# Output projection: the RMS sum of squares moved from a VectorE reduction into an accumulating TensorE matmul

A Trainium2 kernel in raw Bass, reviewed for correctness before it was run.

## The reference

~~~python
import math
import jax, jax.numpy as jnp
from jax import lax
import numpy as np
D_MODEL = 1024
BATCH = 1
SEQ = 2048
DEPTH = 1
DEC_BATCH = 8
DEC_SEQ = 1
PAST_LEN = 1024
PAGE_SIZE = 128
DN_HEADS = 4
DN_DK = 128
DN_DV = 128
CONV_W = 4
CHUNK = 64
AT_HEADS = 8
AT_HD = 64
DIL_PAIRS = ((128, 1), (512, 4), (2048, 16))
WIN_MAX = max(w for w, _ in DIL_PAIRS)
BAND_BLK = 128
NUM_BUCKETS = 32
MAX_DIST = 2048
FFN_HIDDEN = -(-8 * D_MODEL // (3 * 256)) * 256
PLE_DIM = 256
RMS_EPS = 1e-6
DN_QK = DN_HEADS * DN_DK
DN_V = DN_HEADS * DN_DV
CONV_CH = 2 * DN_QK + DN_V
AT_W = AT_HEADS * AT_HD
MIX_W = DN_V + AT_W
IN_SPLITS = (CONV_CH, CONV_CH + DN_V, CONV_CH + DN_V + DN_HEADS, CONV_CH + DN_V + 2 * DN_HEADS,
             CONV_CH + DN_V + 2 * DN_HEADS + AT_W, CONV_CH + DN_V + 2 * DN_HEADS + 2 * AT_W)
IN_COLS = CONV_CH + DN_V + 2 * DN_HEADS + 3 * AT_W
kernel_name = 'hybrid_gated_delta_dilated_swa_step'
def rmsnorm(x, g):
    xf = x.astype(jnp.float32)
    y = xf * lax.rsqrt(jnp.mean(xf * xf, axis=-1, keepdims=True) + RMS_EPS)
    return (y * g.astype(jnp.float32)).astype(x.dtype)
def l2norm(x):
    xf = x.astype(jnp.float32)
    return xf * lax.rsqrt(jnp.sum(xf * xf, axis=-1, keepdims=True) + 1e-6)
def t5_bucket(n):
    max_exact = NUM_BUCKETS // 2
    n = np.asarray(n)
    large = max_exact + (np.log(np.maximum(n, 1) / max_exact) / math.log(MAX_DIST / max_exact)
                         * (NUM_BUCKETS - max_exact)).astype(np.int32)
    large = np.minimum(large, NUM_BUCKETS - 1)
    return np.where(n < max_exact, n, large).astype(np.int32)
def pair_bias(rel_bias, d, nw):
    return rel_bias[t5_bucket(np.arange(nw) * d)].T.astype(jnp.float32)
def short_conv(u, ctx, w):
    t = u.shape[1]
    ucat = jnp.concatenate([ctx.astype(u.dtype), u], axis=1)
    out = ucat[:, 0:t] * w[0]
    for i in range(1, CONV_W):
        out = out + ucat[:, i:i + t] * w[i]
    return out, ucat[:, -(CONV_W - 1):]
def gated_delta_chunked(q, k, v, beta, g):
    q, k, v = (t.astype(jnp.float32) for t in (q, k, v))
    B, S, H, DK = q.shape
    DV = v.shape[-1]
    N = S // CHUNK
    def chunks(t):
        return jnp.moveaxis(t.reshape(B, N, CHUNK, H, -1), 3, 2)
    qc, kc, vc = chunks(q), chunks(k), chunks(v)
    bc = jnp.moveaxis(beta.reshape(B, N, CHUNK, H), 3, 2)
    gc = jnp.cumsum(jnp.moveaxis(g.reshape(B, N, CHUNK, H), 3, 2), axis=-1)
    incl = np.tril(np.ones((CHUNK, CHUNK), bool))
    strict = np.tril(np.ones((CHUNK, CHUNK), bool), -1)
    decay = jnp.exp(jnp.where(incl, gc[..., :, None] - gc[..., None, :], -jnp.inf))
    kb = kc * bc[..., None]
    lower = jnp.where(strict, jnp.einsum('bnhid,bnhjd->bnhij', kb, kc) * decay, 0.0)
    a_mat = lower + jnp.eye(CHUNK, dtype=jnp.float32)
    u = lax.linalg.triangular_solve(a_mat, vc * bc[..., None], left_side=True, lower=True)
    w = lax.linalg.triangular_solve(a_mat, kb * jnp.exp(gc)[..., None], left_side=True, lower=True)
    intra = jnp.where(incl, jnp.einsum('bnhid,bnhjd->bnhij', qc, kc) * decay, 0.0)
    q_dec = qc * jnp.exp(gc)[..., None]
    k_dec = kc * jnp.exp(gc[..., -1:] - gc)[..., None]
    g_last = jnp.exp(gc[..., -1])
    def step(state, xs):
        u_i, w_i, q_i, k_i, a_i, gl_i = xs
        v_new = u_i - jnp.einsum('bhcd,bhde->bhce', w_i, state)
        o_i = jnp.einsum('bhcd,bhde->bhce', q_i, state) + jnp.einsum('bhij,bhje->bhie', a_i, v_new)
        state = state * gl_i[..., None, None] + jnp.einsum('bhcd,bhce->bhde', k_i, v_new)
        return state, o_i
    xs = tuple(jnp.moveaxis(t, 1, 0) for t in (u, w, q_dec, k_dec, intra, g_last))
    s_fin, o = lax.scan(step, jnp.zeros((B, H, DK, DV), jnp.float32), xs)
    o = jnp.moveaxis(jnp.moveaxis(o, 0, 1), 2, 3).reshape(B, S, H, DV)
    return o, s_fin
def gated_delta_recurrent(q, k, v, beta, g, state):
    xs = tuple(jnp.moveaxis(t.astype(jnp.float32), 1, 0) for t in (q, k, v, beta, g))
    def step(s, x):
        q_t, k_t, v_t, b_t, g_t = x
        s = s * jnp.exp(g_t)[..., None, None]
        kv = jnp.einsum('bhd,bhde->bhe', k_t, s)
        delta = (v_t - kv) * b_t[..., None]
        s = s + k_t[..., :, None] * delta[..., None, :]
        return s, jnp.einsum('bhd,bhde->bhe', q_t, s)
    s_fin, o = lax.scan(step, state.astype(jnp.float32), xs)
    return jnp.moveaxis(o, 0, 1), s_fin
def merge_by_denominator(outs, lses):
    wts = jax.nn.softmax(jnp.stack(lses, 0), axis=0)
    return jnp.sum(wts[..., None] * jnp.stack(outs, 0), axis=0)
def band_attention_strided(q, k, v, bias, d, nw):
    B, S, H, E = q.shape
    M = S // d
    nb = -(-M // BAND_BLK)
    Mp = nb * BAND_BLK
    def to_blocks(t):
        t = t.reshape(B, M, d, H, E).transpose(0, 2, 1, 3, 4)
        t = jnp.pad(t, ((0, 0), (0, 0), (0, Mp - M), (0, 0), (0, 0)))
        return t.reshape(B, d, nb, BAND_BLK, H, E)
    def with_prev(t):
        prev = jnp.pad(t, ((0, 0), (0, 0), (1, 0), (0, 0), (0, 0), (0, 0)))[:, :, :-1]
        return jnp.concatenate([prev, t], axis=3)
    qb = to_blocks(q)
    kk = with_prev(to_blocks(k))
    vv = with_prev(to_blocks(v))
    rel = BAND_BLK + np.arange(BAND_BLK)[:, None] - np.arange(2 * BAND_BLK)[None, :]
    m_key = (np.arange(nb)[:, None, None] - 1) * BAND_BLK + np.arange(2 * BAND_BLK)[None, None, :]
    valid = (rel >= 0) & (rel < nw) & (m_key >= 0)
    b = bias[:, np.clip(rel, 0, nw - 1)]
    s = jnp.einsum('bdnqhe,bdnkhe->bdnhqk', qb, kk, preferred_element_type=jnp.float32) * (E ** -0.5) + b
    s = jnp.where(valid[:, None], s, -jnp.inf)
    m = jnp.max(s, axis=-1, keepdims=True)
    pr = jnp.exp(s - m)
    den = jnp.sum(pr, axis=-1)
    o = jnp.einsum('bdnhqk,bdnkhe->bdnqhe', pr, vv.astype(jnp.float32)) / jnp.moveaxis(den, -1, -2)[..., None]
    lse = m[..., 0] + jnp.log(den)
    o = o.reshape(B, d, Mp, H, E)[:, :, :M].transpose(0, 2, 1, 3, 4).reshape(B, S, H, E)
    lse = jnp.moveaxis(lse, -1, -2).reshape(B, d, Mp, H)[:, :, :M].transpose(0, 2, 1, 3).reshape(B, S, H)
    return o, lse
def dilated_attention_prompt(q, k, v, rel_bias):
    outs, lses = [], []
    for w, d in DIL_PAIRS:
        nw = w // d + 1
        o, l = band_attention_strided(q, k, v, pair_bias(rel_bias, d, nw), d, nw)
        outs.append(o)
        lses.append(l)
    n_keep = min(WIN_MAX, q.shape[1])
    return merge_by_denominator(outs, lses), k[:, -n_keep:], v[:, -n_keep:]
def dilated_attention_sample(q, k, v, win_k, win_v, rel_bias):
    W = win_k.shape[1]
    T = q.shape[1]
    E = q.shape[-1]
    kc = jnp.concatenate([win_k.astype(k.dtype), k], axis=1)
    vc = jnp.concatenate([win_v.astype(v.dtype), v], axis=1)
    outs, lses = [], []
    for w, d in DIL_PAIRS:
        nw = w // d + 1
        idx = W + np.arange(T)[:, None] - d * np.arange(nw)[None, :]
        valid = idx >= 0
        idx = np.maximum(idx, 0)
        kg = kc[:, idx]
        vg = vc[:, idx]
        s = jnp.einsum('bthe,btjhe->bthj', q, kg, preferred_element_type=jnp.float32) * (E ** -0.5) + pair_bias(rel_bias, d, nw)
        s = jnp.where(valid[:, None, :], s, -jnp.inf)
        m = jnp.max(s, axis=-1, keepdims=True)
        pr = jnp.exp(s - m)
        den = jnp.sum(pr, axis=-1)
        outs.append(jnp.einsum('bthj,btjhe->bthe', pr, vg.astype(jnp.float32)) / den[..., None])
        lses.append(m[..., 0] + jnp.log(den))
    return merge_by_denominator(outs, lses), kc[:, -W:], vc[:, -W:]
def decoder_layer(x, p, state, rel_bias, g_pre_mix, w_in, conv_w, a_log, dt_bias, g_dn_out, w_out, g_post_mix,
                  g_pre_ffn, w_gate_up, w_down, g_post_ffn, w_ple_proj, w_ple_gate, g_ple):
    B, S, _ = x.shape
    h = rmsnorm(x, g_pre_mix)
    proj = h @ w_in
    qkv_dn, z_dn, b_dn, a_dn, q_at, k_at, v_at = jnp.split(proj, IN_SPLITS, axis=-1)
    conv_ctx = jnp.zeros((B, CONV_W - 1, CONV_CH), x.dtype) if state is None else state[0]
    qkv_c, new_conv = short_conv(qkv_dn, conv_ctx, conv_w)
    qkv_c = jax.nn.silu(qkv_c)
    q, k, v = jnp.split(qkv_c, [DN_QK, 2 * DN_QK], axis=-1)
    q = l2norm(q.reshape(B, S, DN_HEADS, DN_DK)) * (DN_DK ** -0.5)
    k = l2norm(k.reshape(B, S, DN_HEADS, DN_DK))
    v = v.reshape(B, S, DN_HEADS, DN_DV)
    beta = jax.nn.sigmoid(b_dn.astype(jnp.float32))
    g = -jnp.exp(a_log.astype(jnp.float32)) * jax.nn.softplus(a_dn.astype(jnp.float32) + dt_bias.astype(jnp.float32))
    if state is None:
        o_dn, new_delta = gated_delta_chunked(q, k, v, beta, g)
    else:
        o_dn, new_delta = gated_delta_recurrent(q, k, v, beta, g, state[1])
    o_dn = rmsnorm(o_dn.astype(x.dtype), g_dn_out) * jax.nn.silu(z_dn.reshape(B, S, DN_HEADS, DN_DV))
    q_at = q_at.reshape(B, S, AT_HEADS, AT_HD)
    k_at = k_at.reshape(B, S, AT_HEADS, AT_HD)
    v_at = v_at.reshape(B, S, AT_HEADS, AT_HD)
    if state is None:
        o_at, new_wk, new_wv = dilated_attention_prompt(q_at, k_at, v_at, rel_bias)
    else:
        o_at, new_wk, new_wv = dilated_attention_sample(q_at, k_at, v_at, state[2], state[3], rel_bias)
    mix = jnp.concatenate([o_dn.reshape(B, S, DN_V), o_at.astype(x.dtype).reshape(B, S, AT_W)], axis=-1) @ w_out
    x = x + rmsnorm(mix, g_post_mix)
    gt, up = jnp.split(rmsnorm(x, g_pre_ffn) @ w_gate_up, 2, axis=-1)
    x = x + rmsnorm((jax.nn.silu(gt) * up) @ w_down, g_post_ffn)
    x = x + rmsnorm(jax.nn.sigmoid(x @ w_ple_gate) * (p.astype(x.dtype) @ w_ple_proj), g_ple)
    return x, new_conv, new_delta, new_wk, new_wv
def setup_inputs(seed: int = 0) -> dict:
    key = jax.random.key(seed)
    ks = jax.random.split(key, 24)
    f32 = jnp.float32
    def nrm(k, shape, s=1.0):
        return jax.random.normal(k, shape, f32) * s
    def gain(k, shape):
        return 1.0 + 0.02 * jax.random.normal(k, shape, f32)
    w_buf = min(WIN_MAX, PAST_LEN)
    dt = jnp.exp(jax.random.uniform(ks[13], (DEPTH, DN_HEADS), f32, math.log(1e-3), math.log(1e-1)))
    return {
        'x_prompt': nrm(ks[0], (BATCH, SEQ, D_MODEL)),
        'x_sample': nrm(ks[1], (DEC_BATCH, DEC_SEQ, D_MODEL)),
        'cache_conv': nrm(ks[2], (DEPTH, DEC_BATCH, CONV_W - 1, CONV_CH)),
        'state_delta': nrm(ks[3], (DEPTH, DEC_BATCH, DN_HEADS, DN_DK, DN_DV), DN_DK ** -0.5),
        'cache_win_k': nrm(ks[4], (DEPTH, DEC_BATCH, w_buf, AT_HEADS, AT_HD)),
        'cache_win_v': nrm(ks[5], (DEPTH, DEC_BATCH, w_buf, AT_HEADS, AT_HD)),
        'p_prompt': nrm(ks[6], (DEPTH, BATCH, SEQ, PLE_DIM)),
        'p_sample': nrm(ks[7], (DEPTH, DEC_BATCH, DEC_SEQ, PLE_DIM)),
        'rel_bias': nrm(ks[8], (NUM_BUCKETS, AT_HEADS), 0.5),
        'g_pre_mix': gain(ks[9], (DEPTH, D_MODEL)),
        'w_in': nrm(ks[10], (DEPTH, D_MODEL, IN_COLS), D_MODEL ** -0.5),
        'conv_w': nrm(ks[11], (DEPTH, CONV_W, CONV_CH), CONV_W ** -0.5),
        'a_log': jnp.log(jax.random.uniform(ks[12], (DEPTH, DN_HEADS), f32, 1.0, 16.0)),
        'dt_bias': dt + jnp.log(-jnp.expm1(-dt)),
        'g_dn_out': gain(ks[14], (DEPTH, DN_DV)),
        'w_out': nrm(ks[15], (DEPTH, MIX_W, D_MODEL), MIX_W ** -0.5),
        'g_post_mix': gain(ks[16], (DEPTH, D_MODEL)),
        'g_pre_ffn': gain(ks[17], (DEPTH, D_MODEL)),
        'w_gate_up': nrm(ks[18], (DEPTH, D_MODEL, 2 * FFN_HIDDEN), D_MODEL ** -0.5),
        'w_down': nrm(ks[19], (DEPTH, FFN_HIDDEN, D_MODEL), FFN_HIDDEN ** -0.5),
        'g_post_ffn': gain(ks[20], (DEPTH, D_MODEL)),
        'w_ple_proj': nrm(ks[21], (DEPTH, PLE_DIM, D_MODEL), PLE_DIM ** -0.5),
        'w_ple_gate': nrm(ks[22], (DEPTH, D_MODEL, D_MODEL), D_MODEL ** -0.5),
        'g_ple': gain(ks[23], (DEPTH, D_MODEL)),
    }
def reference(x_prompt, x_sample, cache_conv, state_delta, cache_win_k, cache_win_v, p_prompt, p_sample,
              rel_bias, g_pre_mix, w_in, conv_w, a_log, dt_bias, g_dn_out, w_out, g_post_mix,
              g_pre_ffn, w_gate_up, w_down, g_post_ffn, w_ple_proj, w_ple_gate, g_ple):
    yp, ys = x_prompt, x_sample
    conv_p, delta_p, wk_p, wv_p = [], [], [], []
    conv_s, delta_s, wk_s, wv_s = [], [], [], []
    for i in range(DEPTH):
        lw = (g_pre_mix[i], w_in[i], conv_w[i], a_log[i], dt_bias[i], g_dn_out[i], w_out[i], g_post_mix[i],
              g_pre_ffn[i], w_gate_up[i], w_down[i], g_post_ffn[i], w_ple_proj[i], w_ple_gate[i], g_ple[i])
        yp, c1, d1, k1, v1 = decoder_layer(yp, p_prompt[i], None, rel_bias, *lw)
        ys, c2, d2, k2, v2 = decoder_layer(
            ys, p_sample[i], (cache_conv[i], state_delta[i], cache_win_k[i], cache_win_v[i]), rel_bias, *lw)
        conv_p.append(c1); delta_p.append(d1); wk_p.append(k1); wv_p.append(v1)
        conv_s.append(c2); delta_s.append(d2); wk_s.append(k2); wv_s.append(v2)
    return (yp, ys, jnp.stack(conv_p), jnp.stack(delta_p), jnp.stack(wk_p), jnp.stack(wv_p),
            jnp.stack(conv_s), jnp.stack(delta_s), jnp.stack(wk_s), jnp.stack(wv_s))
_drawn_inputs = setup_inputs
def setup_inputs(seed=0):
    import zlib
    import numpy as np
    out = dict(_drawn_inputs(seed))
    spreads = {}
    factors = {'g_dn_out': 4.009,
     'g_post_mix': 3.834,
     'g_pre_ffn': 3.762,
     'g_post_ffn': 20.204,
     'g_ple': 25.544}
    for name, (base, spread) in spreads.items():
        noise = np.random.default_rng([zlib.crc32(name.encode()), seed]).standard_normal(out[name].shape)
        drawn = base * np.exp(spread * noise) if base else spread * noise
        out[name] = __import__('jax').numpy.asarray(drawn.astype(out[name].dtype))
    for name, factor in factors.items():
        out[name] = (out[name] * factor).astype(out[name].dtype)
    return out
~~~

## The kernel before

This version passed the check below.

Parts that the change does not touch are left out, as marked.

~~~python
from contextlib import ExitStack
import numpy as np
import concourse.bass as bass
from concourse import mybir
F32 = mybir.dt.float32
F32R = mybir.dt.float32r
ALU = mybir.AluOpType
ACT = mybir.ActivationFunctionType
AX_X = mybir.AxisListType.X
P = 128
D = 1024
S = 2048
NSAMP = 8
TB = 412
NB = 5
TOK = NB * TB
KD = D // P
HEADS, DK = 4, 128
AH, HD = 8, 64
FF = 2816
KF = FF // P
PLE = 256
KP = PLE // P
EPS = 1e-6
BIG = 1e30
DILS = (1, 4, 16)
UROW = AH * HD + 2 * AH
PAST = 1024
def allocators(nc, ctx):
    semaphores = []
    def sbuf(name, shape, dtype):
        return ctx.enter_context(nc.sbuf_tensor(name, shape, dtype))
    def psum(name, shape, dtype):
        return ctx.enter_context(nc.psum_tensor(name, shape, dtype))
    def sem(name):
        semaphores.append(nc.alloc_semaphore(name))
# ... lines 37 to 48 left out
N_DN, N_Z, N_AT = 12, 4, 12
NT = N_DN + N_Z + N_AT
ROW = 2088
SAMP0 = 3 + S
def norm_and_input_projection(nc, t):
    with ExitStack() as ctx:
# ... lines 55 to 107 left out
        BLK = KD * TB
# ... lines 109 to 115 left out
        CONV_COLS = SAMP0 + 4 * NSAMP - 3
# ... lines 117 to 185 left out
        def _(pool):
            pool.memset(ones_mean[:, :], 1.0 / D).then_inc(consts_set, 1)
            pool.memset(eps[:, :], EPS).then_inc(consts_set, 1)
            def split_lo(c, par):
# ... lines 190 to 205 left out
        def _(act):
# ... lines 207 to 213 left out
            def square(b):
                act.wait_ge(x_loaded[b % 2], 16 * (b // 2 + 1))
                if b:
                    act.wait_ge(sums_done, b)
                act.activation(sq, xb[b % 2].rearrange("p k t -> p (k t)"), ACT.Square).then_inc(squares_done, 1)
            square(0)
            for b in range(NB):
                act.wait_ge(means_done, b + 1)
                if b:
                    act.wait_ge(recips_done, b)
                act.activation(std, mean_ps[:, 0:TB], ACT.Sqrt, bias=eps[:, 0:1]).then_inc(roots_done, 1)
                if b + 1 < NB:
                    square(b + 1)
# ... lines 227 to 267 left out
        def _(pe):
            pe.wait_ge(consts_set, 2)
            def mean(b):
                pe.wait_ge(sums_done, b + 1)
                if b:
                    pe.wait_ge(roots_done, b)
                pe.matmul(mean_ps[:, 0:TB], ones_mean[:, :], ssum, start=True, stop=True).then_inc(means_done, 1)
            def project(c, par, read, before):
                pe.wait_ge(w_lo_done, c + 1)
                for b in range(NB):
# ... lines 278 to 284 left out
                    for k in range(KD):
                        w = slice(k * P, (k + 1) * P)
                        mm = hi_lo_products(pe, proj_ps[:, b, 0:TB], w_hi[:, par, w], w_lo[:, par, w],
                                            h_hi[:, k, cols], h_lo[:, k, cols], k == 0, k == KD - 1)
                    mm.then_inc(proj_done, 1)
            mean(0)
            mean(1)
# ... lines 292 to 307 left out
        def _(dve):
            dve.wait_ge(const_loaded, 32)
            def add_squares(b):
                dve.wait_ge(squares_done, b + 1)
                if b:
                    dve.wait_ge(means_done, b)
                dve.tensor_reduce(ssum, sq.rearrange("p (k t) -> p t k", k=KD), AX_X, ALU.add).then_inc(sums_done, 1)
            add_squares(0)
            for b in range(NB):
                dve.wait_ge(roots_done, b + 1)
                dve.reciprocal(rstd, std).then_inc(recips_done, 1)
                dve.wait_ge(recips_done, b + 1)
                for k in range(KD):
                    m = dve.scalar_tensor_tensor(xb[b % 2][:, k, :], xb[b % 2][:, k, :], gain[:, k:k + 1], rstd,
# ... lines 322 to 379 left out
CH = P
NC = S // CH
LEVELS = 7
C_IDENT, C_TRIU, C_TRIL, C_LEVEL = 0, 1, 2, 3
# ... lines 384 to 403 left out
def delta_and_attention(nc, t):
    with ExitStack() as ctx:
# ... lines 406 to 429 left out
        B = sbuf("pb_B", [P, LEVELS, C4], F32)
# ... lines 431 to 465 left out
        SCORES, TURNS, OUTPUT = 4, 6, 7
        UNITS = len(DILS)
        STEPS = 4 * UNITS
# ... lines 469 to 542 left out
        def _(pool):
            pool.memset(ones_mean[:, :], 1.0 / DK).then_inc(consts_set, 1)
            pool.memset(eps[:, :], EPS).then_inc(consts_set, 1)
            pool.memset(S_[:, :], 0.0).then_inc(consts_set, 1)
# ... lines 547 to 675 left out
        def _(pe):
# ... lines 677 to 745 left out
            def chunk(c, par, more=True):
# ... lines 747 to 835 left out
                pe.wait_ge(s_upd, c + 2)
                pe.matmul(bank(3), ones_mean[:, :], osq[:, :], start=True, stop=True).then_inc(msq_done, 1)
                slot(c, par, 13)
            norms(0)
# ... lines 840 to 846 left out
        def _(dve):
# ... lines 848 to 854 left out
            dtb_all = dtb[:, :].rearrange("p (o h) -> p o h", o=1).broadcast_to([P, NC, HEADS])
            dve.tensor_tensor(g[:, :, :], lt[:, :, 32:36], dtb_all, ALU.add).then_inc(g_steps, 1)
            dve.wait_ge(beta_done, 5)
            dve.scalar_tensor_tensor(g[:, :, :], g[:, :, :], 0.0, gtmp[:, :, :], ALU.max, ALU.add).then_inc(g_steps, 1)
            dve.tensor_scalar(alog[:, :], alog[:, :], -1.0, None, ALU.mult).then_inc(g_steps, 1)
            dve.wait_ge(g_steps, 3)
# ... lines 861 to 868 left out
            def slot(c, par, jj, j):
                if j < STEPS:
# ... lines 871 to 881 left out
                    dve.scalar_tensor_tensor(keys_seen(s[:, j % 2, :], j), keys_seen(bank(SCORES + j % 2), j), HD ** -0.5,
                                             table[:, hs[0]:hs[0] + 3:2, :], ALU.mult, ALU.add).then_inc(biased, 1)
                    dve.wait_ge(biased, c * STEPS + (j + 1))
                    nm = AH * HD + hs[0]
# ... lines 886 to 899 left out
            def chunk(c, par, jj, first=False):
# ... lines 901 to 951 left out
                dve.wait_ge(s1_done, c + 1)
                dve.tensor_tensor(S_[:, :], S_[:, :], bank(3), ALU.add).then_inc(s_upd, 1)
                slot(c, par, jj, 12)
                slot(c, par, jj, 13)
# ... lines 956 to 961 left out
QB = S // P
FLAT = P * 384
# ... lines 964 to 1003 left out
HB = HEADS * NSAMP
NBH = NSAMP * AH
PADS = TOK - S
# ... lines 1007 to 1009 left out
def bias_and_delta_samples(nc, t):
    with ExitStack() as ctx:
# ... lines 1012 to 1083 left out
        def _(act):
            act.wait_ge(loaded, 128)
            act.wait_ge(consts_set, 3)
            act.activation(sq[:, :], dn[:, 0:2 * HB], ACT.Square).then_inc(squares, 1)
            act.wait_ge(norms, 1)
            act.activation(root[:, :], ps[:, 0, 0:2 * HB], ACT.Sqrt, bias=eps[:, 0:1]).then_inc(roots, 1)
# ... lines 1090 to 1104 left out
        def _(pe):
# ... lines 1106 to 1108 left out
            pe.wait_ge(squares, 1)
            pe.matmul(ps[:, 0, 0:2 * HB], ones[:, :], sq[:, :], start=True, stop=True).then_inc(norms, 1)
            pe.wait_ge(products, 1)
            pe.matmul(ps[:, 1, 0:HB], ones[:, :], kq_prod[:, :], start=True, stop=True).then_inc(dots, 1)
# ... lines 1113 to 1125 left out
        def _(dve):
            set_bias_ones(dve)
            dve.wait_ge(loaded, 128)
            dve.wait_ge(consts_set, 3)
            dve.tensor_tensor(by_head(a_log_in), by_head(a_log_in), per_head_all(dtb), ALU.add).then_inc(a_ready, 1)
            copy_bias_rows(dve)
            dve.wait_ge(roots, 1)
# ... lines 1133 to 1141 left out
            dve.wait_ge(ln_done, 1)
            dve.scalar_tensor_tensor(soft[:, :], a_log_in[:, :], 0.0, soft[:, :], ALU.max, ALU.add).then_inc(soft_done, 1)
            dve.wait_ge(soft_done, 1)
            dve.wait_ge(rate_neg, 1)
# ... lines 1146 to 1162 left out
            dve.wait_ge(o_scaled, 1)
            dve.tensor_tensor(o[:, :], o[:, :], osq[:, :], ALU.add).then_inc(o_done, 1)
            dve.wait_ge(scaled, 1)
            for c in range(HB):
                if c % 4 == 0:
                    dve.wait_ge(spread, c // 4 + 1)
                dve.scalar_tensor_tensor(new_state[:, c, :], ps[:, 4 + c // 4 % 4, c % 4 * P:(c % 4 + 1) * P],
                                         kq[:, c, 0:1], new_state[:, c, :], ALU.mult, ALU.add).then_inc(state_done, 1)
            dve.wait_ge(o_roots, 1)
            dve.reciprocal(oroot[:, :], oroot[:, :]).then_inc(o_recips, 1)
# ... lines 1173 to 1177 left out
def attention_samples(t, sbuf, ps, sem):
    NV = len(DILS)
    KEYS = (P, P, PAST // DILS[2])
    FIRST = (0, P, 2 * P)
    SELF = sum(KEYS)
    KC = NSAMP * AH * HD
# ... lines 1184 to 1315 left out
    def vector_program(dve):
        dve.wait_ge(spread_copied, NSAMP)
        dve.wait_ge(keys_loaded, 16 * NV)
        for v in (1, 2, 0):
# ... lines 1320 to 1323 left out
            else:
                dve.wait_ge(first_times_q, 1)
            dve.tensor_reduce(cols[0:KEYS[v], v, :], kv.rearrange("p (c e) -> p c e", e=HD), AX_X, ALU.add).then_inc(cols_done, 1)
        dve.wait_ge(self_dots, 1)
        dve.wait_ge(cols_turned, NV)
        for v in range(NV):
            dve.scalar_tensor_tensor(s[:, FIRST[v]:FIRST[v] + KEYS[v]], ps[0:NBH, 3, FIRST[v]:FIRST[v] + KEYS[v]],
                                     HD ** -0.5, bias[:, v, P - KEYS[v]:P], ALU.mult, ALU.add).then_inc(s_done, 1)
        dve.scalar_tensor_tensor(s[:, SELF:SELF + 1], ps[0:NBH, 2, 0:1], HD ** -0.5, bias[:, 0, P:P + 1],
                                 ALU.mult, ALU.add).then_inc(s_done, 1)
        dve.wait_ge(s_done, NV + 1)
        dve.tensor_reduce(negmax[:, :], s[:, :], AX_X, ALU.max, negate=True).then_inc(max_done, 1)
        dve.wait_ge(e_done, 1)
        dve.scalar_tensor_tensor(den[:, :], e[:, SELF:SELF + 1], NV - 1.0, den[:, :], ALU.mult, ALU.add).then_inc(den_done, 1)
        dve.wait_ge(den_done, 1)
        dve.reciprocal(den[:, :], den[:, :]).then_inc(recip_done, 1)
# ... lines 1340 to 1354 left out
        for half in range(2):
            rows_ = slice(half * HD, (half + 1) * HD)
            dve.tensor_tensor(out[rows_, :, 0:NSAMP], own[rows_, :, :], of_head(6, half), ALU.add).then_inc(out_done, 1)
    starts = (gpsimd_start, scalar_start, tensor_start, vector_start)
    return load_program, load_keys, load_values, store_program, starts, (gpsimd_program, scalar_program, tensor_program, vector_program)
def merge_and_attend_samples(nc, t):
    with ExitStack() as ctx:
        sbuf, psum, sem = allocators(nc, ctx)
        NV = len(DILS)
        NP = QB // 2
# ... lines 1365 to 1417 left out
        def _(dve):
            def step(i, par):
# ... lines 1420 to 1438 left out
                for tile in range(2):
                    m = dve.tensor_reduce(total[:, tile, :], parts[:, tile].rearrange("p v h -> p h v"), AX_X, ALU.add)
                m.then_inc(total_done, 1)
                dve.wait_ge(total_done, i + 1)
# ... lines 1443 to 1482 left out
        def _(act):
            def take(i, par, first=False):
                act.wait_ge(turned, i + 1)
                if not first:
                    act.wait_ge(stored[par], i * 8 - par * 8)
                for tile in range(2):
# ... lines 1489 to 1500 left out
            with act.Fori(1, NP // 2 - 1) as j:
                exponents(2 * j + 1, 1)
                take(2 * j, 0)
                exponents(2 * j + 2, 0)
                take(2 * j + 1, 1)
            exponents(NP - 1, 1)
            take(NP - 2, 0)
            take(NP - 1, 1)
            act_samples(act)
def blocks(engine, step):
    step(0, 0, True)
    with engine.Fori(1, (NB + 1) // 2) as j:
        step(2 * j - 1, 1, False)
        step(2 * j, 0, False)
def output_projection(nc, t):
    with ExitStack() as ctx:
        sbuf, psum, sem = allocators(nc, ctx)
        w_raw = sbuf("pc_w", [P, 2, KD * P], F32)
        w_hi = sbuf("pc_whi", [P, KD, KD * P], F32R)
        w_lo = sbuf("pc_wlo", [P, KD, KD * P], F32R)
        mix = sbuf("pc_mix", [P, KD, TB], F32)
        mix_hi = sbuf("pc_mixhi", [P, 2, KD, TB], F32R)
        mix_lo = sbuf("pc_mixlo", [P, 2, KD, TB], F32R)
        x = sbuf("pc_x", [P, 2, KD, TB], F32)
        out = sbuf("pc_out", [P, 2, KD, TB], F32)
        sq = sbuf("pc_sq", [P, KD, TB], F32)
        ssum = sbuf("pc_ssum", [P, TB], F32)
        rstd = sbuf("pc_rstd", [P, TB], F32)
        gains = sbuf("pc_gains", [P, 2, KD], F32)
        eps = sbuf("pc_eps", [P, 1], F32)
        ones_mean = sbuf("pc_ones", [P, P], F32)
        prod_ps = psum("pc_prod", [P, 7, 512], F32)
        mean_ps = psum("pc_mean", [P, 512], F32)
        gains_loaded = sem("pc_gains_loaded")
        consts_set = sem("pc_consts_set")
        w_loaded = (sem("pc_w_loaded0"), sem("pc_w_loaded1"))
        w_hi_done = sem("pc_w_hi_done")
        w_lo_done = sem("pc_w_lo_done")
        mix_loaded = sem("pc_mix_loaded")
        mix_hi_done = sem("pc_mix_hi_done")
        mix_lo_done = sem("pc_mix_lo_done")
        x_loaded = (sem("pc_x_loaded0"), sem("pc_x_loaded1"))
        prod_done = sem("pc_prod_done")
        bank_read = sem("pc_bank_read")
        squares_done = sem("pc_squares_done")
        sums_done = sem("pc_sums_done")
        means_done = sem("pc_means_done")
        roots_done = sem("pc_roots_done")
        recips_done = sem("pc_recips_done")
        scaled_done = sem("pc_scaled_done")
        x1_done = sem("pc_x1_done")
        h2_done = sem("pc_h2_done")
        stored = (sem("pc_stored0"), sem("pc_stored1"))
        block = ctx.enter_context(nc.Block())
        @block.sync
        def _(sp):
            sp.dma_start(gains[:, 0, :], t["g_post_mix"]).then_inc(gains_loaded, 16)
            sp.dma_start(gains[:, 1, :], t["g_pre_ffn"]).then_inc(gains_loaded, 16)
            def load_w(j, par):
                if not isinstance(j, int):
                    sp.wait_ge(w_lo_done, j - 1)
                sp.dma_start(w_raw[:, par, :], t["w_out"][j]).then_inc(w_loaded[par], 16)
            def load_mix(b):
                sp.wait_ge(mix_lo_done, b)
                sp.dma_start(mix[:, :, :], t["mix"].rearrange("k p t -> p k t")[:, :, bass.ds(b * TB, TB)]
                             ).then_inc(mix_loaded, 16)
            def load_x(b, par):
                sp.dma_start(x[:, par], t["xT"][b]).then_inc(x_loaded[par], 16)
            load_mix(0)
            load_w(0, 0)
            load_w(1, 1)
            with sp.Fori(1, KD // 2) as j:
                load_w(2 * j, 0)
                load_w(2 * j + 1, 1)
            load_x(0, 0)
            load_mix(1)
            load_x(1, 1)
            def finish(b, par):
                sp.wait_ge(x1_done, b + 1)
                sp.dma_start(t["x1"][b], x[:, par]).then_inc(stored[par], 16)
                sp.wait_ge(h2_done, b + 1)
                sp.dma_start(t["h2"][b], out[:, par]).then_inc(stored[par], 16)
            def block_io(b, par):
                load_mix(b + 2)
                finish(b, par)
                sp.wait_ge(stored[par], landed(b, par, 2))
                load_x(b + 2, par)
            for b in range(NB - 2):
                block_io(b, b % 2)
            for b in range(NB - 2, NB):
                finish(b, b % 2)
            for par in range(2):
                sp.wait_ge(stored[par], 32 * ((NB + 1 - par) // 2))
        @block.gpsimd
        def _(pool):
            pool.memset(ones_mean[:, :], 1.0 / D).then_inc(consts_set, 1)
            pool.memset(eps[:, :], EPS).then_inc(consts_set, 1)
            def split_mix(b, par, first):
                pool.wait_ge(mix_hi_done, b + 1)
                pool.tensor_tensor(mix_lo[:, par], mix[:, :, :], mix_hi[:, par].bitcast(F32),
                                   ALU.subtract).then_inc(mix_lo_done, 1)
            def split_w(j, par):
                pool.wait_ge(w_hi_done, j + 1)
                pool.tensor_tensor(w_lo[:, bass.ds(j, 1), :], w_raw[:, par:par + 1, :],
                                   w_hi[:, bass.ds(j, 1), :].bitcast(F32), ALU.subtract).then_inc(w_lo_done, 1)
            split_mix(0, 0, True)
            for_pairs(pool, KD, split_w)
            with pool.Fori(1, (NB + 1) // 2) as j:
                split_mix(2 * j - 1, 1, False)
                split_mix(2 * j, 0, False)
        @block.scalar
        def _(act):
            act.wait_ge(consts_set, 2)
            def split_mix(b, par):
                act.wait_ge(mix_loaded, 16 * b + 16)
                if not isinstance(b, int):
                    act.wait_ge(prod_done, b * KD - KD)
                act.activation(mix_hi[:, par], mix[:, :, :], ACT.Copy).then_inc(mix_hi_done, 1)
            def split_w(j, par):
                act.wait_ge(w_loaded[par], landed(j, par))
                act.activation(w_hi[:, bass.ds(j, 1), :], w_raw[:, par:par + 1, :], ACT.Copy).then_inc(w_hi_done, 1)
            split_mix(0, 0)
            for_pairs(act, KD, split_w)
            def block_work(b, par):
                if not isinstance(b, int):
                    act.wait_ge(stored[par], landed(b, par, 2) - 32)
                for j in range(KD):
                    act.wait_ge(prod_done, b * KD + (j + 1))
                    act.activation(out[:, par, j, :], prod_ps[:, j % 7, 0:TB], ACT.Copy).then_inc(bank_read, 1)
                act.wait_ge(bank_read, b * KD + KD)
                act.activation(sq[:, :, :], out[:, par], ACT.Square).then_inc(squares_done, 1)
                act.wait_ge(means_done, 2 * b + 1)
                act.activation(ssum[:, :], mean_ps[:, 0:TB], ACT.Sqrt, bias=eps[:, 0:1]).then_inc(roots_done, 1)
                act.wait_ge(x1_done, b + 1)
                act.activation(sq[:, :, :], x[:, par], ACT.Square).then_inc(squares_done, 1)
                act.wait_ge(means_done, 2 * b + 2)
                act.activation(ssum[:, :], mean_ps[:, 0:TB], ACT.Sqrt, bias=eps[:, 0:1]).then_inc(roots_done, 1)
            split_mix(1, 1)
            block_work(0, 0)
            with act.Fori(1, NB // 2) as j:
                split_mix(2 * j, 0)
                block_work(2 * j - 1, 1)
                split_mix(2 * j + 1, 1)
                block_work(2 * j, 0)
            split_mix(NB - 1, 0)
            act.wait_ge(stored[1], 32)
            block_work(NB - 2, 1)
            act.wait_ge(stored[0], 64)
            block_work(NB - 1, 0)
        @block.tensor
        def _(pe):
            pe.wait_ge(consts_set, 2)
            def mean(n):
                pe.wait_ge(sums_done, n + 1)
                pe.matmul(mean_ps[:, 0:TB], ones_mean[:, :], ssum[:, :], start=True, stop=True).then_inc(means_done, 1)
            def block_products(b, par, first):
                pe.wait_ge(mix_lo_done, b + 1)
                for j in range(KD):
                    if first:
                        pe.wait_ge(w_lo_done, j + 1)
                    if not first and j == 2:
                        mean(2 * b - 2)
                    if not first and j == 7:
                        mean(2 * b - 1)
                    if j == 7:
                        pe.wait_ge(bank_read, b * KD + 1)
                    elif not first:
                        pe.wait_ge(bank_read, b * KD + (j - 7 if j else 0))
                    for k in range(KD):
                        w = slice(k * P, (k + 1) * P)
                        mm = hi_lo_products(pe, prod_ps[:, j % 7, 0:TB], w_hi[:, j, w], w_lo[:, j, w],
                                            mix_hi[:, par, k, :], mix_lo[:, par, k, :], k == 0, k == KD - 1)
                    mm.then_inc(prod_done, 1)
            blocks(pe, block_products)
            mean(2 * NB - 2)
            mean(2 * NB - 1)
        @block.vector
        def _(dve):
            dve.wait_ge(gains_loaded, 32)
            def rms(n):
                dve.wait_ge(squares_done, n + 1)
                dve.tensor_reduce(ssum[:, :], sq[:, :, :].rearrange("p k t -> p t k"), AX_X, ALU.add).then_inc(sums_done, 1)
                dve.wait_ge(roots_done, n + 1)
                dve.reciprocal(rstd[:, :], ssum[:, :]).then_inc(recips_done, 1)
                dve.wait_ge(recips_done, n + 1)
            def norms(b, par, first):
                rms(2 * b)
                for k in range(KD):
                    m = dve.scalar_tensor_tensor(out[:, par, k, :], out[:, par, k, :], gains[:, 0, k:k + 1],
                                                 rstd[:, :], ALU.mult, ALU.mult)
                m.then_inc(scaled_done, 1)
                dve.wait_ge(x_loaded[par], landed(b, par))
                dve.wait_ge(scaled_done, b + 1)
                dve.tensor_tensor(x[:, par], x[:, par], out[:, par], ALU.add).then_inc(x1_done, 1)
                rms(2 * b + 1)
                for k in range(KD):
                    m = dve.scalar_tensor_tensor(out[:, par, k, :], x[:, par, k, :], gains[:, 1, k:k + 1],
                                                 rstd[:, :], ALU.mult, ALU.mult)
                m.then_inc(h2_done, 1)
            blocks(dve, norms)
def wait_at_least(engine, semaphore, value):
    if not isinstance(value, int) or value > 0:
        engine.wait_ge(semaphore, value)
def gate_and_up(nc, t, shifted):
    with ExitStack() as ctx:
        sbuf, psum, sem = allocators(nc, ctx)
        h_hi = sbuf("pd_h_hi", [P, KD, TOK], F32R)
        h_lo = sbuf("pd_h_lo", [P, KD, TOK], F32R)
        h_raw = sbuf("pd_h", [P, 2, KD, TB], F32)
        w_raw = sbuf("pd_w", [P, 2, KD * P], F32)
        w_hi = sbuf("pd_whi", [P, 2, KD * P], F32R)
        w_lo = sbuf("pd_wlo", [P, 2, KD * P], F32R)
        gate = sbuf("pd_gate", [P, TOK], F32)
        act_row = sbuf("pd_act", [P, TOK], F32)
        prod_ps = psum("pd_prod", [P, NB, 512], F32)
        h_loaded = (sem("pd_h_loaded0"), sem("pd_h_loaded1"))
        h_hi_done = sem("pd_h_hi_done")
        h_lo_done = sem("pd_h_lo_done")
        w_loaded = (sem("pd_w_loaded0"), sem("pd_w_loaded1"))
        w_hi_done = sem("pd_w_hi_done")
        w_lo_done = sem("pd_w_lo_done")
        prod_done = sem("pd_prod_done")
        gates_done = sem("pd_gates_done")
        acts_done = sem("pd_acts_done")
        stored = sem("pd_stored")
        block = ctx.enter_context(nc.Block())
        @block.sync
# ... lines 1728 to 1764 left out
        def _(act):
            def split_hi(c, par):
                act.wait_ge(w_loaded[par], landed(c, par))
                if not isinstance(c, int) or c >= 2:
                    act.wait_ge(prod_done, (c - 1) * NB)
                act.activation(w_hi[:, par, :], w_raw[:, par, :], ACT.Copy).then_inc(w_hi_done, 1)
# ... lines 1771 to 1788 left out
        def _(pe):
            def project(c, par, read, count, waited):
                pe.wait_ge(w_lo_done, c + 1)
                for b in range(NB):
# ... lines 1793 to 1797 left out
                    for k in range(KD):
                        w = slice(k * P, (k + 1) * P)
                        mm = hi_lo_products(pe, prod_ps[:, b, 0:TB], w_hi[:, par, w], w_lo[:, par, w],
                                            h_hi[:, k, cols], h_lo[:, k, cols], k == 0, k == KD - 1)
                    mm.then_inc(prod_done, 1)
            project(0, 0, None, 0, False)
            project(1, 1, gates_done, 0, True)
# ... lines 1805 to 1825 left out
KH = KF // 2
def down_projection(nc, t):
    with ExitStack() as ctx:
# ... lines 1829 to 1836 left out
        out = sbuf("pe_out", [P, KD, TB], F32)
        sq = sbuf("pe_sq", [P, KD, TB], F32)
        ssum = sbuf("pe_ssum", [P, TB], F32)
        rstd = sbuf("pe_rstd", [P, TB], F32)
        gain = sbuf("pe_gain", [P, KD], F32)
        eps = sbuf("pe_eps", [P, 1], F32)
        ones_mean = sbuf("pe_ones", [P, P], F32)
        prod_ps = psum("pe_prod", [P, 4, 512], F32)
        mean_ps = psum("pe_mean", [P, 512], F32)
        gain_loaded = sem("pe_gain_loaded")
        consts_set = sem("pe_consts_set")
# ... lines 1848 to 1857 left out
        bank_read = sem("pe_bank_read")
        squares_done = sem("pe_squares_done")
        sums_done = sem("pe_sums_done")
        means_done = sem("pe_means_done")
        roots_done = sem("pe_roots_done")
        recips_done = sem("pe_recips_done")
        scaled_done = sem("pe_scaled_done")
        x2_done = sem("pe_x2_done")
# ... lines 1866 to 1868 left out
        def _(sp):
# ... lines 1870 to 1881 left out
            def block_io(b, more):
                for j in range(KD if more else KD - 1):
# ... lines 1884 to 1887 left out
                    if j == 4:
                        if not isinstance(b, int) or b:
                            store_x2(b - 1)
                            sp.wait_ge(stored, b * 16)
# ... lines 1892 to 1902 left out
        def _(pool):
            pool.memset(ones_mean[:, :], 1.0 / D).then_inc(consts_set, 1)
            pool.memset(eps[:, :], EPS).then_inc(consts_set, 1)
            with pool.Fori(0, KD * NB // 2) as m:
# ... lines 1907 to 1911 left out
        def _(act):
# ... lines 1913 to 1926 left out
            def block_work(b, more):
                for j in range(KD):
                    if more or j < KD - 1:
                        split_w(b * KD + (j + 1), 0, j + 1)
                        split_w(b * KD + (j + 1), 1, j + 1)
# ... lines 1932 to 1937 left out
                act.wait_ge(bank_read, b * KD + KD)
                act.activation(sq[:, :, :], out[:, :, :], ACT.Square).then_inc(squares_done, 1)
                act.wait_ge(means_done, b + 1)
                act.activation(ssum[:, :], mean_ps[:, 0:TB], ACT.Sqrt, bias=eps[:, 0:1]).then_inc(roots_done, 1)
            split_w(0, 0, 0)
            split_w(0, 1, 0)
# ... lines 1944 to 1949 left out
        def _(pe):
            pe.wait_ge(consts_set, 2)
            def mean(b):
                pe.wait_ge(sums_done, b + 1)
                pe.matmul(mean_ps[:, 0:TB], ones_mean[:, :], ssum[:, :], start=True, stop=True).then_inc(means_done, 1)
            def block_products(b):
                for j in range(KD):
                    if j == 1 and not isinstance(b, int):
                        mean(b - 1)
                    wait_at_least(pe, bank_read, b * KD + (j - 3))
                    for k in range(KF):
# ... lines 1961 to 1965 left out
                        w = slice(k % KH * P, (k % KH + 1) * P)
                        mm = hi_lo_products(pe, prod_ps[:, j % 4, 0:TB], w_hi[:, q, w], w_lo[:, q, w],
                                            a_hi[:, k, :], a_lo[:, k, :], k == 0, k == KF - 1)
                        if k == KH - 1:
                            mm.then_inc(w_half_read, 1)
                        if j == KD - 1 and k % 2 and k < KF - 1:
                            mm.then_inc(a_read, 1)
                    mm.then_inc(prod_done, 1)
            block_products(0)
            with pe.Fori(1, NB) as b:
# ... lines 1976 to 1978 left out
        def _(dve):
# ... lines 1980 to 1986 left out
            def norm(b):
                dve.wait_ge(squares_done, b + 1)
                dve.tensor_reduce(ssum[:, :], sq[:, :, :].rearrange("p k t -> p t k"), AX_X, ALU.add).then_inc(sums_done, 1)
                dve.wait_ge(roots_done, b + 1)
                dve.reciprocal(rstd[:, :], ssum[:, :]).then_inc(recips_done, 1)
                dve.wait_ge(recips_done, b + 1)
                for k in range(KD):
                    m = dve.scalar_tensor_tensor(out[:, k, :], out[:, k, :], gain[:, k:k + 1], rstd[:, :],
# ... lines 1995 to 1997 left out
                dve.wait_ge(scaled_done, b + 1)
                dve.tensor_tensor(x[:, :, :], x[:, :, :], out[:, :, :], ALU.add).then_inc(x2_done, 1)
            split_a(0)
            with dve.Fori(0, NB - 1) as b:
# ... lines 2002 to 2004 left out
def embedding_gate(nc, t):
    with ExitStack() as ctx:
# ... lines 2007 to 2018 left out
        gated = sbuf("pf_gated", [P, 2, KD, TB], F32)
        sq = sbuf("pf_sq", [P, KD, TB], F32)
        ssum = sbuf("pf_ssum", [P, TB], F32)
        rstd = sbuf("pf_rstd", [P, TB], F32)
        gain = sbuf("pf_gain", [P, KD], F32)
        eps = sbuf("pf_eps", [P, 1], F32)
        ones_mean = sbuf("pf_ones", [P, P], F32)
        proj_ps = psum("pf_proj", [P, 4, 512], F32)
        gate_ps = psum("pf_gate", [P, 2, 512], F32)
        mean_ps = psum("pf_mean", [P, 512], F32)
        gain_loaded = sem("pf_gain_loaded")
        consts_set = sem("pf_consts_set")
# ... lines 2031 to 2054 left out
        WEIGHTS = ((wp_hi, wp_lo), (wg_hi, wg_lo))
        AHEAD = 4
# ... lines 2057 to 2087 left out
        def _(pool):
            pool.memset(ones_mean[:, :], 1.0 / D).then_inc(consts_set, 1)
            pool.memset(eps[:, :], EPS).then_inc(consts_set, 1)
            def split_block(b, par):
                pool.wait_ge(p_hi_done, b + 1)
                pool.tensor_tensor(p_lo[:, :, :], p_raw[:, :, :], p_hi[:, :, :].bitcast(F32), ALU.subtract).then_inc(p_lo_done, 1)
                for k in range(0, KD, 2):
                    pool.wait_ge(x_hi_done, b * KD + (k + 1))
                    pool.tensor_tensor(x_lo[:, k, :], x[:, par, k, :], x_hi[:, k, :].bitcast(F32),
                                       ALU.subtract).then_inc(x_lo_even_done, 1)
            def add(b, par):
                pool.wait_ge(scaled_done, b + 1)
                pool.wait_ge(x_lo_odd_done, b * (KD // 2) + KD // 2)
                pool.tensor_tensor(x[:, par], x[:, par], gated[:, par], ALU.add).then_inc(y_done, 1)
            split_block(0, 0)
            with pool.Fori(0, NB // 2) as j:
# ... lines 2104 to 2109 left out
        def _(act):
# ... lines 2111 to 2122 left out
            def block_work(b, par, more):
# ... lines 2124 to 2132 left out
                act.wait_ge(gated_done, b * KD + KD)
                act.activation(sq[:, :, :], gated[:, par], ACT.Square).then_inc(squares_done, 1)
                act.wait_ge(means_done, b + 1)
                act.activation(ssum[:, :], mean_ps[:, 0:TB], ACT.Sqrt, bias=eps[:, 0:1]).then_inc(roots_done, 1)
            def split_w(j):
                for kind, (hi, _) in enumerate(WEIGHTS):
# ... lines 2139 to 2150 left out
        def _(pe):
            pe.wait_ge(consts_set, 2)
            LEAD = 2
            def mean(b):
                pe.wait_ge(sums_done, b + 1)
                pe.matmul(mean_ps[:, 0:TB], ones_mean[:, :], ssum[:, :], start=True, stop=True).then_inc(means_done, 1)
            def project(b, j, first):
                if first:
                    pe.wait_ge(w_lo_done, 2 * j + 1)
                wait_at_least(pe, gated_done, b * KD + (j - 3))
                for k in range(KP):
                    w = slice(k * P, (k + 1) * P)
                    mm = hi_lo_products(pe, proj_ps[:, j % 4, 0:TB], wp_hi[:, j, w], wp_lo[:, j, w],
                                        p_hi[:, k, :], p_lo[:, k, :], k == 0, k == KP - 1)
                mm.then_inc(proj_done, 1)
            def block_products(b, par, first):
                pe.wait_ge(p_lo_done, b + 1)
                for j in range(LEAD):
                    project(b, j, first)
                for j in range(KD):
# ... lines 2171 to 2177 left out
                    for k in range(KD):
# ... lines 2179 to 2183 left out
                        if j == KD - 1 and k < KD - 1:
                            mm.then_inc(x_read, 1)
                    mm.then_inc(gate_done, 1)
            blocks(pe, block_products)
            mean(NB - 1)
        @block.vector
        def _(dve):
# ... lines 2191 to 2201 left out
            def block_work(b, par, more):
                for j in range(KD):
# ... lines 2204 to 2209 left out
                    dve.tensor_tensor(gated[:, par, j, :], proj_ps[:, j % 4, 0:TB], gated[:, par, j, :],
                                      ALU.mult).then_inc(gated_done, 1)
                dve.wait_ge(squares_done, b + 1)
                dve.tensor_reduce(ssum[:, :], sq[:, :, :].rearrange("p k t -> p t k"), AX_X, ALU.add).then_inc(sums_done, 1)
                dve.wait_ge(roots_done, b + 1)
                dve.reciprocal(rstd[:, :], ssum[:, :]).then_inc(recips_done, 1)
                dve.wait_ge(recips_done, b + 1)
                for k in range(KD):
                    m = dve.scalar_tensor_tensor(gated[:, par, k, :], gated[:, par, k, :], gain[:, k:k + 1],
# ... lines 2219 to 2234 left out
SCRATCH = {"dn": (12, P, S), "dn_samp": (12, P, NSAMP), "z": (4, P, TOK), "at4": (12, P, S), "at16": (12, P, S),
           "ba": (36, TOK), "bias_flat": (len(DILS), AH, FLAT), "U": (len(DILS), S, UROW), "mix": (KD, P, TOK),
           "x1": (NB, P, KD, TB), "h2": (NB, P, KD, TB), "a": (KF, P, TOK), "x2": (NB, P, KD, TB)}
RESULTS = {"y": (NB, P, KD, TB), "at": (12, P, TOK), "conv_tail": (12, P, 3), "conv_samp": (12, P, NSAMP, 3),
           "delta": (HEADS, P, P), "new_state": (NSAMP, HEADS, P, P),
           "new_cache_k": (NSAMP, PAST, AH * HD), "new_cache_v": (NSAMP, PAST, AH * HD)}
def build(nc, t):
    for name, shape in SCRATCH.items():
        t[name] = nc.dram_tensor("scratch_" + name, list(shape), F32, kind="Internal").ap()
    with nc.semaphore("caches_shifted") as shifted:
# ... lines 2245 to 2297 left out
def kernel(**inputs):
# ... lines 2299 to 2302 left out
    for name, a in layouts({n: np.asarray(a) for n, a in inputs.items()}).items():
        arrays["in_" + name] = np.ascontiguousarray(a)
        t[name] = nc.dram_tensor("in_" + name, list(a.shape), F32, kind="ExternalInput").ap()
    for name, shape in RESULTS.items():
        t[name] = nc.dram_tensor("out_" + name, list(shape), F32, kind="ExternalOutput").ap()
# ... lines 2308 to 2320 left out
~~~

## The change

The two RMS norms in `output_projection` no longer reduce the squared block over its eight feature tiles on VectorE. TensorE reads `sq` directly and accumulates eight matmuls with `ones_mean` into `mean_ps`, so one step gives the mean over all 1024 features. The `sums_done` hop disappears: TensorE now waits on `squares_done`. ScalarE waits on `recips_done` before it overwrites `ssum`.

~~~diff
--- before.py
+++ after.py
@@ -1542,9 +1542,8 @@
         x_loaded = (sem("pc_x_loaded0"), sem("pc_x_loaded1"))
         prod_done = sem("pc_prod_done")
         bank_read = sem("pc_bank_read")
         squares_done = sem("pc_squares_done")
-        sums_done = sem("pc_sums_done")
         means_done = sem("pc_means_done")
         roots_done = sem("pc_roots_done")
         recips_done = sem("pc_recips_done")
         scaled_done = sem("pc_scaled_done")
@@ -1629,8 +1628,10 @@
                     act.activation(out[:, par, j, :], prod_ps[:, j % 7, 0:TB], ACT.Copy).then_inc(bank_read, 1)
                 act.wait_ge(bank_read, b * KD + KD)
                 act.activation(sq[:, :, :], out[:, par], ACT.Square).then_inc(squares_done, 1)
                 act.wait_ge(means_done, 2 * b + 1)
+                if not isinstance(b, int) or b:
+                    act.wait_ge(recips_done, 2 * b)
                 act.activation(ssum[:, :], mean_ps[:, 0:TB], ACT.Sqrt, bias=eps[:, 0:1]).then_inc(roots_done, 1)
                 act.wait_ge(x1_done, b + 1)
                 act.activation(sq[:, :, :], x[:, par], ACT.Square).then_inc(squares_done, 1)
                 act.wait_ge(means_done, 2 * b + 2)
@@ -1650,10 +1651,12 @@
         @block.tensor
         def _(pe):
             pe.wait_ge(consts_set, 2)
             def mean(n):
-                pe.wait_ge(sums_done, n + 1)
-                pe.matmul(mean_ps[:, 0:TB], ones_mean[:, :], ssum[:, :], start=True, stop=True).then_inc(means_done, 1)
+                pe.wait_ge(squares_done, n + 1)
+                for k in range(KD):
+                    mm = pe.matmul(mean_ps[:, 0:TB], ones_mean[:, :], sq[:, k, :], start=k == 0, stop=k == KD - 1)
+                mm.then_inc(means_done, 1)
             def block_products(b, par, first):
                 pe.wait_ge(mix_lo_done, b + 1)
                 for j in range(KD):
                     if first:
@@ -1677,10 +1680,8 @@
         @block.vector
         def _(dve):
             dve.wait_ge(gains_loaded, 32)
             def rms(n):
-                dve.wait_ge(squares_done, n + 1)
-                dve.tensor_reduce(ssum[:, :], sq[:, :, :].rearrange("p k t -> p t k"), AX_X, ALU.add).then_inc(sums_done, 1)
                 dve.wait_ge(roots_done, n + 1)
                 dve.reciprocal(rstd[:, :], ssum[:, :]).then_inc(recips_done, 1)
                 dve.wait_ge(recips_done, n + 1)
             def norms(b, par, first):
~~~

## The check

The check is the build for the chip, then a run in the instruction-level simulator with its race detector on. The run must end, and the outputs must be finite and agree with the reference within bounds. The ways it can end:

A. it passes
B. a data race: two accesses to the same memory (SBUF, PSUM or DRAM) that nothing orders, a PSUM bank conflict among them
C. a semaphore race: a wait that different increments can meet, or an increment or clear that is not ordered with a wait and can change what the wait sees
D. deadlock or hang: instructions wait on each other for ever, whether the build finds the cycle, the simulator stops, or the run times out
E. NaN or inf turns up in an output or on the way
F. wrong values: finite, but they differ from the reference by more than the check allows
G. a read of memory that was never written or still holds another tile's data, or an access out of bounds
H. the build refuses the kernel: no space, an operand or instruction that the hardware rules do not allow, or a check of the builder such as low-precision accumulation
I. the chip stops the program with an error

## The review, before the run

Notation: norm n = 2b is the post-mix norm of block b, and n = 2b+1 is the pre-FFN norm. NB = 5, so n runs from 0 to 9.

**`sq`, ScalarE writes and TensorE reads.** `mean(n)` waits `squares_done >= n+1`, and only ScalarE increments that semaphore, in order. The next Square comes after `act.wait_ge(means_done, 2 * b + 1)` or `2 * b + 2`. `means_done` sits on the eighth matmul, and matmuls complete in order, so all eight reads are over. Safe.

**`ssum`, ScalarE writes and VectorE reads.** The old reduction no longer holds ScalarE back.
- Odd n: `x1_done >= b+1` comes after reciprocal 2b. Safe.
- Even n: the new `recips_done >= 2*b` means reciprocals 0 to 2b-1 are done. At b = 1 it asks for 2, which is reciprocals 0 and 1. At b = 4 it asks for 8.
- Block 0 has no earlier reader and skips the wait. Blocks 1 to 4 take the wait; a register value of b would take it through `not isinstance(b, int)`. Safe.

**`mean_ps`, TensorE writes and ScalarE reads.**
- Even to odd: root 2b reaches VectorE through `roots_done`, then `x1_done`, then Square 2b+1, then `squares_done`. This chain is explicit.
- Odd to even: `mean(2b+2)` waits for Square 2b+2, which ScalarE issues after Sqrt 2b+1. Formerly VectorE had also observed `roots_done` before it raised `sums_done`.
- What remains is ScalarE's in-order completion, with the copies and `act.wait_ge(bank_read, b * KD + KD)` in between. The passing kernel relies on the same property on VectorE: `m.then_inc(scaled_done, 1)` on the last of eight instructions covers all eight. Acceptable.

**`rstd`, VectorE only.** The pre-FFN multiplies of block b read `rstd`, and reciprocal 2b+2 then overwrites it. The old reduction raised `sums_done` behind those multiplies, so `roots_done` also proved that they had finished. Now only VectorE's program order separates them. This is a write after a read on one strict FIFO engine, not the read-after-write that the Trainium skill's VectorE page calls unsafe. The `roots_done` wait also delays the write in practice. Within a block, `scaled_done` still separates the pair.

**`out` and `x`.** VectorE no longer waits on `squares_done`. `roots_done` now carries it: Square, TensorE's `squares_done` wait, `means_done`, Sqrt, `roots_done`. So in-place scaling of `out` follows Square's read. `h2_done`, and hence the reload of `x`, follows Square's read of `x`.

**Deadlock.**
- At block b, j = 2, `mean(2b-2)` needs Square 2b-2. That needs only block b-1's products, which are already issued.
- At j = 7, `mean(2b-1)` needs `x1_done >= b`, which needs root 2b-2, which needs `means_done >= 2b-1` from j = 2 and `recips_done >= 2b-2`.
- That last value comes from reciprocal 2b-3, which needs root 2b-3, earlier on ScalarE. There is no cycle.
- `mean(2b-1)` still precedes the `bank_read >= b*KD+1` wait. The two tail means serve block 4.

**Counts.** `squares_done`, `means_done`, `roots_done` and `recips_done` each end at 10. No reference to `sums_done` remains in this function.

**PSUM.** Seven product banks plus one mean bank make eight. The accumulation starts at k = 0 and stops at k = 7, contiguously. It runs before the product group of that j opens and in its own bank. 412 fp32 columns fit one 512-column bank.

**Shapes and numerics.** `sq[:, k, :]` is [128, 412] fp32, like the former moving operand `ssum`. `ones_mean` is 1/1024, and 8 × 128 rows give the true mean in fp32 accumulation. Only the summation order changes.

Least trust: the block boundary, where `rstd` reuse and the `mean_ps` handover rest on in-order execution within an engine.

Chances: A 0.75, B 0.17, C 0.01, D 0.02, E 0.01, F 0.01, G 0.01, H 0.02, I 0.00.

Forecast: A

## The result

The version failed with a data race.

~~~text
RaceCondition: Single-core race (core 0)
WRITE(pc_rstd) without proper synchronization with prior op READ(pc_rstd) which is DVE instruction #1388, but this WRITE is only synchronized with DVE instructions through #1380.
Prior Instruction I-8249 : DVE TensorScalarPtr out=[dt.float32@pc_out_set+2884:[[6592, 128], [1, 412]]] in=[dt.float32@pc_x_set+2884:[[6592, 128], [1, 412]], dt.float32@pc_gains_set+15:[[16, 128], [1, 1]], dt.float32@pc_rstd_set:[[412, 128], [1, 412]]] op0=AluOpType.mult reverse0=False op1=AluOpType.mult reverse1=False apply_transpose=False is_tensor_scalar_addr=False is_scalar_tensor_tensor=True is_tensor_tensor_scan=False negate_second_output=False  update:S[pc_h2_done]++1
Current Instruction I-8264 : DVE Reciprocal wait:S[pc_roots_done]>=R[DVE_tmp_8261] out=[dt.float32@pc_rstd_set:[[412, 128], [1, 412]]] in=[dt.float32@pc_ssum_set:[[412, 128], [1, 412]]]  update:S[pc_recips_done]++1
~~~

## The repair

A later version passed the same check. Against the failing version:

~~~diff
--- before.py
+++ after.py
@@ -1679,18 +1679,20 @@
             mean(2 * NB - 1)
         @block.vector
         def _(dve):
             dve.wait_ge(gains_loaded, 32)
             def rms(n):
                 dve.wait_ge(roots_done, n + 1)
                 dve.reciprocal(rstd[:, :], ssum[:, :]).then_inc(recips_done, 1)
                 dve.wait_ge(recips_done, n + 1)
             def norms(b, par, first):
+                if not first:
+                    dve.wait_ge(h2_done, b)
                 rms(2 * b)
                 for k in range(KD):
                     m = dve.scalar_tensor_tensor(out[:, par, k, :], out[:, par, k, :], gains[:, 0, k:k + 1],
                                                  rstd[:, :], ALU.mult, ALU.mult)
                 m.then_inc(scaled_done, 1)
                 dve.wait_ge(x_loaded[par], landed(b, par))
                 dve.wait_ge(scaled_done, b + 1)
                 dve.tensor_tensor(x[:, par], x[:, par], out[:, par], ALU.add).then_inc(x1_done, 1)
                 rms(2 * b + 1)
~~~

## Why

**The fault.** `rstd` is reused from one block to the next with no semaphore between its last readers and its next writer. The change removed the instruction that had supplied that ordering.

In `norms`, the last loop of block b runs eight multiplies that read `rstd[:, :]`. Only the eighth raises a semaphore, `m.then_inc(h2_done, 1)`. The next block enters `rms(2 * b)`, which after the change reads:

- `dve.wait_ge(roots_done, n + 1)`
- `dve.reciprocal(rstd[:, :], ssum[:, :])`

**Before the change.** `rms` began with `dve.tensor_reduce(ssum[:, :], ...)`, which raised `sums_done`. That reduction stood behind the eight multiplies on VectorE. TensorE waited for `sums_done` and raised `means_done`, ScalarE waited for that and raised `roots_done`, and VectorE waited for `roots_done`. VectorE thus learned by a round trip that its own reduction, and the multiplies in front of it, had finished.

**After the change.** TensorE waits on `squares_done`, which ScalarE raises, so the round trip no longer passes through a VectorE instruction behind the multiplies. For norm 2 the chain into `roots_done` holds these VectorE facts:

- `recips_done >= 2`, the wait that the change added on ScalarE, covers reciprocals 0 and 1.
- `x1_done >= 1`, which ScalarE waited for before Square 1, covers an earlier instruction.

VectorE's own `dve.wait_ge(recips_done, n + 1)` also stops at reciprocal 1. Nothing in the chain mentions `h2_done`.

**The message.**

- The reader writes `pc_out_set+2884` and reads `pc_gains_set+15`. 2884 is 7 × 412, so par is 0 and k is 7. 15 is 8 + 7, so the gain is `gains[:, 1, 7]`. It raises `pc_h2_done`, so it is the last pre-FFN multiply of an even block.
- It is #1388, and synchronisation reaches #1380. The difference is 8, the number of multiplies, so #1380 fits reciprocal 1, directly before them.
- The writer waits on a register value, so it lies in the loop of `blocks`. Its identifier is 15 above the reader's. If identifiers rise in build order, the reader is in `step(0, 0, True)`. The writer is then the first reciprocal of the loop body, norm 2 on the trip j = 1. The loop's own par-0 multiplies come later in the code than that reciprocal.

**The repair.** One addition does all of it: `if not first:` with `dve.wait_ge(h2_done, b)` before `rms(2 * b)`. `h2_done` rises once per block, so at block b the value b means that the last multiply of block b-1 is complete. The other seven stand ahead of it on the same in-order engine. Block 0 has no earlier reader and skips the wait.

This cures the fault, since the reciprocal cannot start before its readers have finished. It can add no deadlock: the waited-for multiplies are earlier in VectorE's own program. The diff contains nothing else, so the accumulating matmul, the new ScalarE wait and the removal of `sums_done` all stand in the passing version.

**Not settled.** The tool named one pair. By the same count the later block boundaries lack the order too, because the waits on `stored` shown for ScalarE concern the block two back. No run shows those pairs reported separately. No run shows wrong values.

## On a chip

No run above shows harm on a chip. The Trainium skill's VectorE page reports stale data for a same-engine read after a write without a semaphore, but reports no measurement of this case, a write after a read. The root that the reciprocal waits for normally arrives late, so harm looks unlikely, but that is timing and no semaphore guarantees it.

## The review in hindsight

The review found the exact place and the exact cause, then excused it. Under `rstd` it says: "Now only VectorE's program order separates them. This is a write after a read on one strict FIFO engine, not the read-after-write that the Trainium skill's VectorE page calls unsafe." It assumed, unchecked, that the race detector accepts program order for a write after a read. The page's silence on that case was taken as permission.

The next sentence, "The `roots_done` wait also delays the write in practice", puts delay in place of order. Following `roots_done` back with numbers gives `recips_done >= 2` for norm 2, which ends at reciprocal 1, eight multiplies too early. The review had itself counted that value under `ssum`.

The comparison with `m.then_inc(scaled_done, 1)` under `mean_ps` shows something else. There a later instruction's increment is actually waited for, and in-order completion extends it backwards. For `rstd` at the block boundary no increment behind the multiplies was waited for at all. The kernel's own `dve.wait_ge(scaled_done, b + 1)`, a VectorE wait on VectorE, was a sign that program order is not relied on alone, though that wait guards a read after a write of `out` and so did not settle this case by itself.

The review named this spot as deserving the least trust and gave B 0.17, yet forecast A.

## What to carry to other kernels

When a change deletes an instruction or a semaphore hop, list every ordering that it carried, including those of buffers it never touched. Here a reduction on `sq` was also the only proof that the previous block's last reads of `rstd` had finished. In this run the race detector reported a write after a read on the same VectorE as a race, because no wait reached the reader's completion. Follow the wait in front of the write back to the newest own-engine instruction it proves complete, and compare that with the last reader.
